# A change to a kernel

A Trainium2 kernel in Tile. Each change is traced through the code before it is run; then its result is given, and at the end why.

## The inputs

From the reference program:

~~~python
D_MODEL = 1024
BATCH = 1
SEQ = 128
DEPTH = 2
DEC_BATCH = 1
DEC_SEQ = 1024
PAST_LEN = 128
GRID_W = 64
N_HEADS = 8
N_KV_HEADS = 2
HEAD_DIM = 64
ATTN_WIDTH = N_HEADS * HEAD_DIM
KV_WIDTH = N_KV_HEADS * HEAD_DIM
CONV_WIDTH = D_MODEL // 4
CONV_GROUPS = 4
CONV_KSIZE = 31
HYENA_WIDTH = D_MODEL // 4
HYENA_ORDER = 2
HYENA_SHORT = 3
HYENA_POS_BANDS = 16
HYENA_POS_DIM = 1 + 2 * HYENA_POS_BANDS
HYENA_FILTER_HIDDEN = 64
HYENA_MIN_DECAY = math.log(1e-2) / 1.5
HYENA_MAX_DECAY = math.log(1e-2) / 0.3
MIX_WIDTH = ATTN_WIDTH + CONV_WIDTH + HYENA_WIDTH
IN_WIDTH = ATTN_WIDTH + 2 * KV_WIDTH + 2 * CONV_WIDTH + (HYENA_ORDER + 1) * HYENA_WIDTH
IN_SPLITS = (ATTN_WIDTH, ATTN_WIDTH + KV_WIDTH, ATTN_WIDTH + 2 * KV_WIDTH,
             ATTN_WIDTH + 2 * KV_WIDTH + 2 * CONV_WIDTH)
FFN_DIM = 2816
FFN_KSIZE = 3
ROPE_BASE = 10000.0
NORM_EPS = 1e-6
Q_BLOCK = 128
kernel_name = "hybrid_conv_gqa_hyena_prefix_dit_step"
~~~

The reference program's inputs, by name, type and shape:

~~~text
x_prompt: float32 [1, 128, 1024]
x_sample: float32 [1, 1024, 1024]
cache_k: float32 [1, 2, 128, 2, 64]
cache_v: float32 [1, 2, 128, 2, 64]
c: float32 [1, 1024]
c_ctx: float32 [1024]
norm1: float32 [2, 1024]
norm2: float32 [2, 1024]
w_mod: float32 [2, 1024, 6144]
b_mod: float32 [2, 6144]
w_in: float32 [2, 1024, 2048]
q_norm: float32 [2, 64]
k_norm: float32 [2, 64]
conv_dw_w: float32 [2, 31, 256]
conv_dw_b: float32 [2, 256]
conv_gn_w: float32 [2, 256]
conv_gn_b: float32 [2, 256]
conv_pw_w: float32 [2, 256, 256]
conv_pw_b: float32 [2, 256]
hy_short_w: float32 [2, 3, 768]
hy_short_b: float32 [2, 768]
hy_f_w1: float32 [2, 33, 64]
hy_f_b1: float32 [2, 64]
hy_f_w2: float32 [2, 64, 64]
hy_f_b2: float32 [2, 64]
hy_f_w3: float32 [2, 64, 1024]
hy_f_b3: float32 [2, 1024]
hy_freq: float32 [2, 64]
hy_bias: float32 [2, 2, 256]
w_o: float32 [2, 1024, 1024]
ffn_w_up: float32 [2, 1024, 5632]
ffn_dw_w: float32 [2, 3, 5632]
ffn_dw_b: float32 [2, 5632]
ffn_w_down: float32 [2, 2816, 1024]
final_norm: float32 [1024]
~~~

## The kernel

This version passes the check below. Parts that the changes do not touch are left out, as marked.

~~~python
import math
from contextlib import ExitStack
import numpy as np
import concourse.bass as bass
import concourse.tile as tile
from concourse import mybir
F32 = mybir.dt.float32
F32R = mybir.dt.float32r
AF = mybir.ActivationFunctionType
ALU = mybir.AluOpType
AX = mybir.AxisListType
DM = 1024
NP = 128
L = 1024
NT = NP + L
DEPTH = 2
EPS = 1e-6
SQH = math.sqrt(0.5)
SEG = [(0, 384), (384, 768), (768, 1152)]
PARTS = {0: [(0, 0, 128), (1, 128, 384)], 1: [(1, 384, 768)], 2: [(1, 768, 1152)]}
# ... lines 21 to 26 stand in the diff
    hi = np.ldexp(np.round(m * 4096.0) / 4096.0, e)
    lo = a - hi
    m, e = np.frexp(lo)
    lo = np.ldexp(np.round(m * 4096.0) / 4096.0, e)
# ... lines 31 to 37 left out
        th = math.pi * ((2 * k + 1) * (8 * p + r) % 4096) / 2048.0
# ... lines 39 to 52 left out
        o.append(np.concatenate([x[0] for x in h] + [x[1] for x in h], axis=1))
    c["dfte"] = np.stack(o)
    th = math.pi * ((2 * k + 1) * p % 512) / 256.0
# ... lines 56 to 58 left out
    z, win = [], []
# ... lines 60 to 67 left out
    ws = win[1].reshape(128, 8, 256)
# ... lines 69 to 71 left out
    cs = np.zeros((128, 2, L), np.float32)
# ... lines 73 to 75 left out
        cs[d, 0] = cs[d + 64, 0] = np.cos(ang)
        s = np.sin(ang)
        cs[d, 1] = cs[d + 64, 1] = -s if d % 32 < 16 else s
# ... lines 79 to 88 left out
class Kern:
    def __init__(self, ctx, tc, ins, outs, dbg=None):
        self.tc, self.nc, self.i, self.o = tc, tc.nc, ins, outs
        self.dbg = dbg or {}
        self.one = ctx.enter_context(tc.tile_pool(name="one", bufs=1))
        self.wp = ctx.enter_context(tc.tile_pool(name="wp", bufs=2))
# ... lines 95 to 100 stand in the diff
    def ring(self, ctx, name, m, t, side=None):
        r = {}
        if m:
            r["m"] = self.pool(ctx, name + "m", m, side)
        r["t"] = self.psum(ctx, name + "t", t, side)
        return r
    def psum(self, ctx, name, bufs, side=None):
        return ctx.enter_context(self.tc.tile_pool(name=name, bufs=bufs, space=bass.MemoryType.PSUM, side=side, reuse_waits="tile"))
    def use(self, r):
        self.r = r
    def stream(self, gen, r):
        while True:
            old, self.r = self.r, r
            try:
                x = next(gen, Kern)
            finally:
                self.r = old
            if x is Kern:
                return
            yield x
    def pool(self, ctx, name, bufs, side=None):
        return ctx.enter_context(self.tc.tile_pool(name=name, bufs=bufs, side=side, reuse_waits="tile"))
    def M(self, name, dt=F32):
# ... lines 124 to 129 stand in the diff
        return self.sm.tile(shape, dt, tag=name, name=name, bufs=bufs)
    def dram(self, shape, name):
# ... lines 132 to 136 left out
    def act(self, out, in_, f=AF.Identity, **k):
        return self.nc.scalar.activation(out, in_, f, **k)
    def tt(self, out, a, b, op, eng=None):
        return (eng or self.nc.vector).tensor_tensor(out, a, b, op=op)
    def add(self, out, a, b, eng=None):
        return self.tt(out, a, b, ALU.add, eng)
    def sub(self, out, a, b, eng=None):
        return self.tt(out, a, b, ALU.subtract, eng)
    def mul(self, out, a, b, eng=None):
        return self.tt(out, a, b, ALU.mult, eng)
    def stt(self, out, a, s, b, op0, op1, eng=None):
        return (eng or self.nc.vector).scalar_tensor_tensor(out, a, s, b, op0=op0, op1=op1)
    def hilo(self, hi, lo, src, hi_eng="act", lo_eng=None):
        if hi_eng == "act":
            self.nc.scalar.copy(hi, src)
        else:
            hi_eng.tensor_copy(hi, src)
        self.tt(lo, src, hi.bitcast(F32), ALU.subtract, lo_eng)
    def mm(self, out, l, r, start, stop):
        self.nc.tensor.matmul(out, l, r, start=start, stop=stop)
    def mm3(self, out, lh, ll, rh, rl, start, stop):
        self.mm(out, lh, rh, start, False)
        self.mm(out, lh, rl, False, False)
        self.mm(out, ll, rh, False, stop)
    def tr(self, out, in_):
        n = in_.shape[0]
        self.nc.tensor.transpose(out, in_, self.ident[:n, :n])
    def wload(self, src):
        nc = self.nc
        raw = self.wp.tile([128, 512], F32, tag="wr", name="wraw", bufs=3)
# ... lines 167 to 194 stand in the diff
        cst = self.one.tile([128, 260], F32, name="cst")
        nc.sync.dma_start(cst[:], i["cst"])
        self.ident, self.blk, self.sel, self.inv1k = cst[:, :128], cst[:, 128:256], cst[:, 256:258], cst[:, 258:260]
        self.eps = self.one.tile([128, 2], F32, name="eps")
# ... lines 199 to 207 left out
        self.modT = [self.one.tile([128, 2, 48], F32, name=f"mod{l}") for l in range(DEPTH)]
        self.aff = [self.one.tile([128, 2, 2, 8], F32, name=f"aff{l}") for l in range(DEPTH)]
# ... lines 210 to 222 left out
        self.g2D = self.dram([2, 128, 1153], "g2D")
        self.mixD = [self.dram([2, 8, 128, NT], f"mixD{l}") for l in range(DEPTH)]
        self.qD = self.dram([4, 2, 128, L], "qD")
        self.kD = self.dram([2, 128, NT], "kD")
        self.vD = self.dram([128, 9, 2, 128], "vD")
        self.qpD = self.dram([4, 128, 128], "qpD")
# ... lines 229 to 235 stand in the diff
            ws = []
            for k in range(k0, k0 + n):
                w = wm.tile([128, 2048], F32, tag="wm", name="wmod")
# ... lines 239 to 241 left out
            t = self.T("modp")
            for k, w in enumerate(ws):
# ... lines 244 to 250 stand in the diff
            yield
        t2 = self.T("modt")
# ... lines 253 to 259 left out
        for which, bank, off, nv in ((0, 0, 8, V_N1), (1, 2, 32, V_N2)):
            if bank == b:
                for c in range(2):
# ... lines 263 to 276 stand in the diff
        t = self.A("rms")
        for j in range(3):
            self.mm(t[:, 2 * j : 2 * j + 2], acc[:, a + 128 * j : a + 128 * j + 128], self.inv1k, True, True)
        sd = self.small([128, 3], "sd")
        self.act(sd[:], t[:, 0:6].rearrange("p (a b) -> p a b", b=2)[:, :, 0], AF.Sqrt, bias=self.eps[:, 0:1])
        rr = self.small([128, 3], "rr")
        nc.vector.reciprocal(rr[:], sd[:])
        R = self.A("rmsb")
# ... lines 285 to 304 stand in the diff
        for x in xs:
            for j in range(0, x.shape[-1], 128):
                self.mm(t[:, 2 * n : 2 * n + 2], x[:, j : j + 128], self.sel, True, True)
                n += 1
        return t[:, : 2 * n].rearrange("p (n e) -> p n e", e=2)
    def bcast64(self, r, n0, n1, name):
        R = self.A(name)
        for j in range(n0, n1):
            for u in range(2):
                self.mm(R[64 * u : 64 * u + 64, 128 * (j - n0) : 128 * (j - n0) + 128],
                        r[:, j, u : u + 1].to_broadcast([128, 64]), self.ident, True, True)
        return R
# ... lines 317 to 347 left out
    def filt_taps(self, l, o, r, eng):
# ... lines 349 to 360 left out
        eo = self.M("eo")
# ... lines 362 to 368 stand in the diff
        class f:
            p = fp
            hid = fp.tile([65, NT], F32, tag="fhid", name="fhid", bufs=1)
            w3, hb = {}, {}
        self.f = f
        nc.gpsimd.memset(f.hid[64:65, :], 1.0)
        nc.sync.dma_start(f.hid[0:64, :], self.hidD[64 * l : 64 * l + 64, :])
        for o in range(2):
            f.w3[o] = fp.tile([65, 512], F32, tag="fw3", name="fw3", bufs=1)
            nc.sync.dma_start(f.w3[o][:], self.i["hyw3"][l, o])
            f.hb[o] = fp.tile([1, 256], F32, tag="fhb", name="fhb", bufs=1)
            nc.sync.dma_start(f.hb[o][:], self.i["hybias"][l, o])
            yield from self.filt_one(l, o, eng or nc.vector)
            self.filt_prompt(l, o, eng)
            yield
    def filt_one(self, l, o, eng):
        nc, f = self.nc, self.f
        xs = {}
# ... lines 387 to 421 left out
        (s2, _), (_, d2) = sd(2, (0, 1))
# ... lines 423 to 426 left out
        E1, E3 = two("fE13")
# ... lines 428 to 430 left out
        (s1r, d1r), (s1i, d1i) = sd(1, (0, 1))
        yield
# ... lines 433 to 440 stand in the diff
        self.sub(C, d1i, d1r, eng)
        self.sub(B, d3i, d3r, eng)
# ... lines 443 to 446 left out
        def v(x):
            return x.rearrange("p (c x) -> p c x", c=2)
# ... lines 449 to 463 stand in the diff
    def filt_prompt(self, l, o, eng=None):
# ... lines 465 to 467 left out
        F = f.p.tile([128, 768], F32R, tag="fm", name="fmt", bufs=2)
        nc.gpsimd.dma_start(F[:, :512], self.i["dftp"][0])
        for half in range(2):
# ... lines 471 to 480 left out
        raw = self.hs.tile([128, 1156], F32, tag="raw", name="raw", bufs=1)
# ... lines 482 to 488 left out
        z = self.hs.tile([128, 1156], F32, tag="zs", name="zs", bufs=3)
# ... lines 490 to 539 left out
        X = self.T("xp")
# ... lines 541 to 547 left out
        def v(x):
            return x.rearrange("p (c x) -> p c x", c=2)
# ... lines 550 to 562 left out
    def hy_conv(self, l, o):
        nc = self.nc
        eng = nc.gpsimd
# ... lines 566 to 574 left out
        def part(F, n, r):
            t = self.T("ft")
            uh, ul = self.u[r]
            for c in range(2):
                j = 128 * (2 * n + c)
                self.mm3(t[:, 256 * c : 256 * c + 256], F[:, j : j + 128], F[:, 512 + j : 640 + j], uh, ul, True, True)
            return t
# ... lines 582 to 605 left out
        O0, O2 = two("o02")
# ... lines 607 to 609 left out
        A, C, B, D = (t[:, 256 * k : 256 * k + 256] for k in range(4))
# ... lines 611 to 663 left out
        V, W = two("vw")
# ... lines 665 to 679 left out
        for n in range(4):
# ... lines 681 to 694 left out
            F = self.hq.tile([128, 1024], F32R, tag="fm", name="imat", bufs=2)
# ... lines 696 to 703 left out
    def hyena(self, l, za, zb):
# ... lines 705 to 720 left out
        self.mul(m[:, 0:256], t[:, 0:256], self.load_g1(4))
        self.up = self.hq.tile([128, 512], F32R, tag="up", name="up", bufs=1)
# ... lines 723 to 736 stand in the diff
                t2 = self.T("y2t")
# ... lines 738 to 747 left out
        t2 = self.T("yp2t")
# ... lines 749 to 754 left out
    def mix_out(self, l, c, x, a, b):
        nc = self.nc
        for p in range(0, b - a, 512):
            n = min(512, b - a - p)
            h, lo = self.M("mh", F32R), self.M("ml", F32R)
            self.hilo(h[:, :n], lo[:, :n], x[:, p : p + n])
# ... lines 761 to 798 stand in the diff
        self.nc.sync.dma_start(self.qpD[j], ms[0][:, 0:128])
        for s in range(3):
            self.rope_out(l, ms[s], s, lambda p, a, b: self.qD[j, p, :, a:b])
    def do_k(self, l, ts):
        nc = self.nc
        ms = self.normed(ts, self.vec[l][:, V_KN : V_KN + 1], 1.0 / 64, self.eps[:, 0:1])
        nc.sync.dma_start(self.kpD[:], ms[0][:, 0:128])
# ... lines 806 to 812 stand in the diff
        nc.sync.dma_start(self.kD[1, :, L:NT], lo[:, :128].bitcast(F32))
    def do_v(self, l, ts):
        nc = self.nc
        def put(src, c, n):
# ... lines 817 to 819 left out
            for k in range(n):
                self.hilo(y[:, k, :, 0, :], y[:, k, :, 1, :], z[:, k])
# ... lines 822 to 829 stand in the diff
        for g in ((0,), (1, 2, 3, 4), (5, 6, 7, 8)):
            t = self.A("vt")
# ... lines 832 to 842 left out
        nc.sync.dma_start(m[:, :128], self.i["cv"][l])
        put(m[:, :128], 8, 1)
# ... lines 845 to 890 stand in the diff
                    z = self.short(l, m - 10, ts)
                    keep[m] = z
                    if m == 11:
                        bg = self.stream(self.hyena(l, keep[10], keep[11]), hyr)
# ... lines 895 to 908 left out
                else:
                    self.do_glu(l, m - 6, keep[m + 2], ts)
# ... lines 911 to 957 stand in the diff
        for g in range(2):
            t = kp.tile([128, 128], F32, tag=f"kp{g}", name="kpt")
# ... lines 960 to 964 left out
        for j in range(4):
# ... lines 966 to 985 left out
            m = self.M("ppm")
            nc.scalar.copy(m[:, :256], t[:, :256])
# ... lines 988 to 1001 stand in the diff
            Q.append((a, b))
        yield Q
        for half in range(2):
            for a, b in Q:
                mx = self.small([128, 4], "mx")
                for k in range(4):
                    S = self.sp.tile([128, 3, 512], F32, tag="S", name="S")
# ... lines 1009 to 1011 left out
                    nc.vector.tensor_reduce(mx[:, k : k + 1], S[:, :, :384], op=ALU.max, axis=AX.XY)
                    if k == 3:
# ... lines 1014 to 1023 stand in the diff
        pend, acc = [], {}
        def drain(n):
            while len(pend) > n:
# ... lines 1027 to 1049 stand in the diff
                    P = ap.tile([128, 1024], F32, tag="p", name="p", bufs=2)
# ... lines 1051 to 1086 stand in the diff
        for c in range(2):
            u = cp.tile([128, 158 + 1054], F32, tag=f"u{c}", name="cu")
# ... lines 1089 to 1100 left out
        xh, xl = [], []
# ... lines 1102 to 1144 left out
    def phase3(self, l, bgf):
        nc = self.nc
# ... lines 1147 to 1176 stand in the diff
    def free_x(self):
        self.xs.close()
    def phase4(self, l):
# ... lines 1180 to 1186 stand in the diff
            fp = self.pool(ctx, f"fp{l}", 1)
            pd = [fp.tile([128, 1156], F32, tag=f"pd{k}", name="pd") for k in range(2)]
# ... lines 1189 to 1261 left out
                    self.nc.sync.dma_start(self.o["y"][:, c, a:b], m[:, :384])
        self.free_x()
# ... lines 1264 to 1290 stand in the diff
                yield from self.mod(l, b, wm, 2)
        def mods1(wm):
# ... lines 1293 to 1299 stand in the diff
        self.phase2(1, mods1)
        self.phase3(1, None)
        self.phase4(1)
        self.final()
def _pack(x):
# ... lines 1305 to 1329 left out
    def pieces(w, m):
# ... lines 1331 to 1337 stand in the diff
    a["ckT"] = x["cache_k"][0].transpose(0, 2, 3, 1).reshape(DEPTH, 128, 128)
    a["cv"] = x["cache_v"][0].reshape(DEPTH, 128, 128)
# ... lines 1340 to 1356 left out
def build(tc, ins, outs, dbg=None):
# ... lines 1358 to 1371 left out
~~~

## The check

Each version is built for the chip and then run in the instruction-level simulator with its race detector on. The run must end, and the outputs must be finite and agree with the reference within bounds. A version can fail by a data race, a semaphore race, a deadlock, NaN or inf, wrong values, a read of memory that it has not written, or a refusal by the build. The simulator fills memory that was never written with NaN and refuses most reads of bytes that still belong to an earlier tile. Tile gives a tile its slot at its first write; tiles of one tag take their slots in the order in which the code first writes them, while other ready work may be reordered; a deadlock over slots is found when the kernel is built.

## Change 1, to the kernel above

~~~diff
--- before.py
+++ after.py
@@ -21,6 +21,7 @@
 V_N1, V_N2, V_BMOD, V_QN, V_KN, V_CW, V_CB, V_GW, V_GB, V_PB = 0, 8, 16, 64, 65, 66, 128, 130, 132, 134
 V_SW, V_SB, V_FW, V_FB, V_FN, NV = 136, 154, 160, 292, 336, 344
 PAIRS = [(0, 4), (2, 6), (1, 3), (5, 7)]
+MIX = [6, 7, 4, 5, 0, 1, 2, 3]
 def _split(a):
     a = np.asarray(a, np.float64)
     m, e = np.frexp(a)
@@ -95,6 +96,7 @@
         self.sm = ctx.enter_context(tc.tile_pool(name="sm", bufs=2))
         self.dp = ctx.enter_context(tc.tile_pool(name="dp", bufs=1, space=bass.MemoryType.DRAM))
         self.n = 0
+        self.wl_eng = tc.nc.gpsimd
     def uid(self):
         self.n += 1
         return self.n
@@ -124,6 +126,8 @@
         return self.r["m"].tile([128, 512], dt, tag="m", name=name)
     def T(self, name):
         return self.r["t"].tile([128, 512], F32, tag="t", name=name)
+    def N(self, name, tag, bufs, dt=F32):
+        return self.np.tile([128, 384], dt, tag=tag, name=name, bufs=bufs)
     def A(self, name):
         return self.r.get("a", self.r["t"]).tile([128, 512], F32, tag="t", name=name)
     def small(self, shape, name, dt=F32, bufs=2):
@@ -167,28 +171,37 @@
         wh = self.wp.tile([128, 512], F32R, tag="wh", name="whi", bufs=3)
         wl = self.wp.tile([128, 512], F32R, tag="wl", name="wlo", bufs=3)
         nc.sync.dma_start(raw[:], src)
-        self.hilo(wh[:], wl[:], raw[:])
+        self.hilo(wh[:], wl[:], raw[:], lo_eng=self.wl_eng)
         return wh, wl
     def wqueue(self, srcs, ahead=2, prio=600):
         q, got, pos = list(srcs), [], [0]
-        def get():
+        def get(more=ahead):
             k = pos[0]
             pos[0] += 1
-            while len(got) < min(len(q), k + 1 + ahead):
+            while len(got) < min(len(q), k + 1 + more):
                 with self.tc.high_priority(offset=prio):
                     got.append(self.wload(q[len(got)]))
             w, got[k] = got[k], None
             return w
         return get
-    def dense(self, w, xh, xl, name, segs=SEG):
-        ts = [self.T(name) for _ in segs]
-        for h in range(2):
-            wh, wl = w()
-            for t, (a, b) in zip(ts, segs):
-                for k in range(4):
-                    c = 4 * h + k
-                    self.mm3(t[:, : b - a], wh[:, 128 * k : 128 * k + 128], wl[:, 128 * k : 128 * k + 128],
-                             xh[c][:, a:b], xl[c][:, a:b], c == 0, c == 7)
+    def dense(self, w, xh, xl, name, by_seg=False, order=range(8)):
+        ts = [self.T(name) for _ in SEG]
+        def part(h, wh, wl, t, a, b):
+            for k in range(4):
+                n = 4 * h + k
+                c = order[n]
+                self.mm3(t[:, : b - a], wh[:, 128 * k : 128 * k + 128], wl[:, 128 * k : 128 * k + 128],
+                         xh[c][:, a:b], xl[c][:, a:b], n == 0, n == 7)
+        if by_seg:
+            ws = [w(), w(1)]
+            for t, (a, b) in zip(ts, SEG):
+                for h in range(2):
+                    part(h, *ws[h], t, a, b)
+        else:
+            for h in range(2):
+                wp = w()
+                for t, (a, b) in zip(ts, SEG):
+                    part(h, *wp, t, a, b)
         return ts
     def setup(self):
         nc, i = self.nc, self.i
@@ -229,7 +242,6 @@
         self.kpD = self.dram([128, 128], "kpD")
         self.vpD = self.dram([128, 128], "vpD")
         self.uD = self.dram([2, 128, NT], "uD")
-        self.acc = self.one.tile([128, NT], F32, name="acc")
     def mod(self, l, b, wm, n):
         nc, m = self.nc, None
         for k0 in range(0, 8, n):
@@ -244,7 +256,7 @@
                 for q in range(4):
                     self.mm(t[32 * q : 32 * q + 32, :], self.cpad[:, k0 + k, :], w[:, 512 * q : 512 * q + 512], k == 0, k == n - 1)
             if m is None:
-                m = self.small([128, 512], "modm", bufs=1)
+                m = wm.tile([128, 512], F32, tag="modm", name="modm", bufs=1)
                 nc.scalar.copy(m[:], t[:])
             else:
                 self.add(m[:], m[:], t[:])
@@ -263,14 +275,14 @@
                     self.stt(self.aff[l][:, which, c, :], self.modT[l][:, c, off : off + 8], 1.0, v[:, nv : nv + 8],
                              ALU.add, ALU.mult)
         yield
-    def rms_acc(self, acc, c, x, seg):
+    def rms_acc(self, acc, c, x, seg, eng=None):
         a, b = seg
         if c == 0:
             self.act(acc[:, a:b], x[:, a:b], AF.Square)
         else:
             m = self.M("sq")
             self.act(m[:, : b - a], x[:, a:b], AF.Square)
-            self.add(acc[:, a:b], acc[:, a:b], m[:, : b - a])
+            self.add(acc[:, a:b], acc[:, a:b], m[:, : b - a], eng)
     def rms_bcast(self, acc, seg):
         nc = self.nc
         a, b = seg
@@ -285,20 +297,22 @@
         for j in range(3):
             self.mm(R[:, 128 * j : 128 * j + 128], rr[:, j : j + 1].to_broadcast([128, 128]), self.ident, True, True)
         return R
-    def norm_mod(self, l, which, x, acc, hh, hl, bg=None):
-        sh = 0 if which == 0 else 24
+    def norm_mod(self, l, which, x, acc, hh, hl):
+        nc, sh = self.nc, 0 if which == 0 else 24
         for s, (a, b) in enumerate(SEG):
             R = self.rms_bcast(acc, (a, b))
             for c in range(8):
-                m = self.M("nt")
+                m = self.N("nt", "nw", 5)
                 self.mul(m[:, : b - a], x(c, a, b), R[:, : b - a])
                 for cond, u, v in PARTS[s]:
-                    self.act(m[:, u - a : v - a], m[:, u - a : v - a], AF.Identity,
-                             scale=self.aff[l][:, which, cond, c : c + 1], bias=self.modT[l][:, cond, sh + c : sh + c + 1])
-                self.hilo(hh[c][:, a:b], hl[c][:, a:b], m[:, : b - a])
+                    y = m[:, u - a : v - a]
+                    A, B = self.aff[l][:, which, cond, c : c + 1], self.modT[l][:, cond, sh + c : sh + c + 1]
+                    if c % 2 == 0:
+                        self.act(y, y, AF.Identity, scale=A, bias=B)
+                    else:
+                        nc.gpsimd.tensor_scalar(y, y, A, B, op0=ALU.mult, op1=ALU.add)
+                self.hilo(hh[c][:, a:b], hl[c][:, a:b], m[:, : b - a], lo_eng=nc.gpsimd if c % 4 == 3 else None)
                 self.dump(f"h{which}{l}", m[:, : b - a], lambda d: d[:, c, a:b])
-                if c % 4 == 3 and bg is not None:
-                    next(bg, None)
     def sums64(self, xs, t=None, n0=0):
         t = self.A("s64") if t is None else t
         n = n0
@@ -362,7 +376,7 @@
         self.add(eo[:, 0:256], h[:, 0:256], h[:, 256:512], eng)
         self.sub(eo[:, 256:512], h[:, 0:256], h[:, 256:512], eng)
         x = f.p.tile([128, 1024], F32R, tag="fe", name="eos", bufs=2)
-        self.hilo(x[:, 0:512], x[:, 512:1024], eo[:], lo_eng=eng)
+        self.hilo(x[:, 0:512], x[:, 512:1024], eo[:])
         return x
     def filt(self, l, fp, eng=None):
         nc = self.nc
@@ -433,8 +447,8 @@
         (s3r, d3r), (s3i, d3i) = sd(3, (0, 1))
         yield
         O0, O2 = s1r, s1i
-        self.add(O0, s1r, s3r, eng)
-        self.sub(O2, s1i, s3i, eng)
+        self.add(O0, s1r, s3r)
+        self.sub(O2, s1i, s3i)
         A, B = self.M("fA")[:], self.M("fB")[:]
         C, D = d1i, d3r
         self.add(A, d1r, d1i, eng)
@@ -449,15 +463,15 @@
         for n, (E, X, sc) in enumerate(((E0, O0, 1.0), (E2, O2, 1.0))):
             t = f.p.tile([128, 1024], F32, tag="fb", name="fK", bufs=7)
             k = t[:].rearrange("p (c u x) -> p c u x", c=2, u=2)
-            self.add(k[:, :, 0, :], v(E), v(X), eng)
-            self.sub(k[:, :, 1, :], v(E), v(X), eng)
+            self.add(k[:, :, 0, :], v(E), v(X))
+            self.sub(k[:, :, 1, :], v(E), v(X))
             nc.sync.dma_start(self.khD[l][o, n], t[:])
             self.dump(f"khat{l}{o}", t[:], lambda d: d[n])
         for n, sc in ((2, SQH), (3, -SQH)):
             t = f.p.tile([128, 1024], F32, tag="fb", name="fK", bufs=7)
             k = t[:].rearrange("p (c u x) -> p c u x", c=2, u=2)
-            self.stt(k[:, :, 0, :], v(A), sc, v(E1), ALU.mult, ALU.add, eng)
-            self.stt(k[:, :, 1, :], v(C), sc, v(E3), ALU.mult, ALU.add, eng)
+            self.stt(k[:, :, 0, :], v(A), sc, v(E1), ALU.mult, ALU.add)
+            self.stt(k[:, :, 1, :], v(C), sc, v(E3), ALU.mult, ALU.add)
             nc.sync.dma_start(self.khD[l][o, n], t[:])
             self.dump(f"khat{l}{o}", t[:], lambda d: d[n])
         yield
@@ -723,14 +737,15 @@
         self.hilo(self.up[:, 0:256], self.up[:, 256:512], m[:, 0:256])
         self.u = u2
         yield
-        g2 = []
-        for c in range(2):
-            g = self.hs.tile([128, 1156], F32, tag="zs", name="g2", bufs=3)
-            nc.sync.dma_start(g[:, :1153], self.g2D[c])
-            g2.append(g)
-        out = [self.hs.tile([128, NT], F32, tag="raw" if c == 0 else "zs", name="hyo", bufs=1 if c == 0 else 3) for c in range(2)]
+        g2, out = [], []
         for y in self.hy_conv(l, 1):
             if y is not None:
+                if not g2:
+                    for c in range(2):
+                        g = self.hs.tile([128, 1156], F32, tag="zs", name="g2", bufs=3)
+                        nc.sync.dma_start(g[:, :1153], self.g2D[c])
+                        g2.append(g)
+                        out.append(self.hs.tile([128, NT], F32, tag="zs" if c else "raw", name="hyo", bufs=3 if c else 1))
                 n, t = y
                 m = self.M("y2")
                 nc.scalar.copy(m[:], t[:])
@@ -761,38 +776,35 @@
             nc.sync.dma_start(self.mixD[l][0, c, :, a + p : a + p + n], h[:, :n].bitcast(F32))
             nc.sync.dma_start(self.mixD[l][1, c, :, a + p : a + p + n], lo[:, :n].bitcast(F32))
         self.dump(f"mix{l}", x, lambda d: d[:, c, a:b])
-    def rope(self, x, a, b, hi, lo):
-        nc, n = self.nc, b - a
-        sh = self.M("sh")
+    def rope_out(self, l, x, s, dst):
+        nc, g = self.nc, self.nc.gpsimd
+        o, (a, b) = (128, (0, 256)) if s == 0 else (0, ((256, 640), (640, 1024))[s - 1])
+        n = b - a
+        x = x[:, o : o + n]
+        sh, hi, lo = (self.N(t, "rp", 6, dt) for t, dt in (("sh", F32), ("rh", F32R), ("rl", F32R)))
         nc.vector.stream_shuffle(sh[:, :n], x, [(k + 16) % 32 for k in range(32)])
-        t, g = self.M("rt"), nc.gpsimd
-        self.mul(t[:, :n], x, self.cs[:, a:b], g)
+        self.mul(x, x, self.cs[:, a:b], g)
         self.mul(sh[:, :n], sh[:, :n], self.cs[:, L + a : L + b], g)
-        self.add(t[:, :n], t[:, :n], sh[:, :n])
-        self.hilo(hi, lo, t[:, :n])
-    def rope_out(self, l, x, s, dst):
-        o, (a, b) = (128, (0, 256)) if s == 0 else (0, ((256, 640), (640, 1024))[s - 1])
-        hi, lo = self.M("rh", F32R), self.M("rl", F32R)
-        n = b - a
-        self.rope(x[:, o : o + n], a, b, hi[:, :n], lo[:, :n])
-        self.nc.sync.dma_start(dst(0, a, b), hi[:, :n].bitcast(F32))
-        self.nc.sync.dma_start(dst(1, a, b), lo[:, :n].bitcast(F32))
+        self.add(x, x, sh[:, :n])
+        self.hilo(hi[:, :n], lo[:, :n], x)
+        nc.sync.dma_start(dst(0, a, b), hi[:, :n].bitcast(F32))
+        nc.sync.dma_start(dst(1, a, b), lo[:, :n].bitcast(F32))
     def normed(self, ts, w, scale, eps):
-        nc, ms, sq = self.nc, [], []
-        for t in ts:
-            m = self.M("nsq")
-            self.act(m[:, :384], t[:, :384], AF.Square)
-            sq.append(m[:, :384])
-        for t in ts:
-            m = self.M("nw")
-            self.act(m[:, :384], t[:, :384], AF.Copy, scale=w)
+        nc, ms = self.nc, []
+        t2 = self.A("s64")
+        for s, t in enumerate(ts):
+            q = self.N("nsq", "nsq", 2)
+            self.act(q[:], t[:, :384], AF.Square)
+            m = self.N("nw", "nw", 5)
+            self.act(m[:], t[:, :384], AF.Copy, scale=w)
             ms.append(m)
+            view = self.sums64([q], t2, 3 * s)
         sd = self.small([128, 9, 2], "nsd")
-        self.act(sd[:], self.sums64(sq), AF.Sqrt, scale=scale, bias=eps)
+        self.act(sd[:], view, AF.Sqrt, scale=scale, bias=eps)
         nc.vector.reciprocal(sd[:], sd[:])
         for s in range(3):
             R = self.bcast64(sd, 3 * s, 3 * s + 3, "nr")
-            self.mul(ms[s][:, :384], ms[s][:, :384], R[:, :384])
+            self.mul(ms[s][:], ms[s][:], R[:, :384])
         return ms
     def do_q(self, l, j, ts):
         ms = self.normed(ts, self.vec[l][:, V_QN : V_QN + 1], 1.0, self.eps[:, 1:2])
@@ -806,7 +818,7 @@
         nc.sync.dma_start(self.o["nk"][l], ms[0][:, 0:128])
         for s in range(3):
             self.rope_out(l, ms[s], s, lambda p, a, b: self.kD[p, :, a:b])
-        m, hi, lo = self.M("ck"), self.M("ckh", F32R), self.M("ckl", F32R)
+        m, hi, lo = self.N("ck", "rp", 6), self.N("ckh", "rp", 6, F32R), self.N("ckl", "rp", 6, F32R)
         nc.sync.dma_start(m[:, :128], self.i["ckT"][l])
         self.hilo(hi[:, :128], lo[:, :128], m[:, :128])
         nc.sync.dma_start(self.kD[0, :, L:NT], hi[:, :128].bitcast(F32))
@@ -822,8 +834,8 @@
             nc.sync.dma_start(self.vD[:, c : c + n].rearrange("p b g e -> p (b g e)"), x[:, : 256 * n].bitcast(F32))
         ms = []
         for s in range(3):
-            m = self.M("vraw")
-            nc.scalar.copy(m[:, :384], ts[s][:, :384])
+            m = self.N("vraw", "nw", 5)
+            nc.scalar.copy(m[:], ts[s][:, :384])
             ms.append(m)
         nc.sync.dma_start(self.o["nv"][l], ms[0][:, 0:128])
         blocks = [(s, b) for s in range(3) for b in range(3)]
@@ -845,46 +857,46 @@
     def do_gate(self, ts):
         ms = []
         for t in ts:
-            m = self.gp.tile([128, 384], F32, tag="th", name="th", bufs=3)
+            m = self.N("th", "nw", 5)
             self.act(m[:], t[:, :384], AF.Tanh, scale=0.5)
             ms.append(m)
         return ms
     def do_glu(self, l, c, th, ta):
         for s, (a, b) in enumerate(SEG):
-            m = self.M("glu")
-            self.stt(m[:, :384], th[s][:], 1.0, ta[s][:, :384], ALU.add, ALU.mult)
-            self.nc.sync.dma_start(self.uD[c, :, a:b], m[:, :384])
+            self.stt(th[s][:], th[s][:], 1.0, ta[s][:, :384], ALU.add, ALU.mult)
+            self.nc.sync.dma_start(self.uD[c, :, a:b], th[s][:])
     def open_short(self):
         self.hctx = ExitStack()
         self.hs = self.pool(self.hctx, f"hs{self.uid()}", 1, "right")
     def phase1(self, l, x, pre):
         nc = self.nc
         with ExitStack() as ctx:
-            main = self.ring(ctx, f"p{l}", 6, 5)
-            main["a"] = self.psum(ctx, f"pa{l}", 1)
-            self.use(main)
             hp = self.pool(ctx, f"h{l}", 8)
             hh = [hp.tile([128, NT], F32R, tag="hh", name="hh") for _ in range(8)]
             hl = [hp.tile([128, NT], F32R, tag="hl", name="hl") for _ in range(8)]
-            cp = self.pool(ctx, f"cs{l}", 1)
-            self.gp = cp
-            self.cs = cp.tile([128, 2 * L], F32, tag="cs", name="cs")
-            order = [10, 11, 12, 13, 14, 15, 4, 5, 0, 1, 2, 3, 8, 6, 9, 7]
+            self.wl_eng = nc.gpsimd
+            main = self.ring(ctx, f"p{l}", 2, 4)
+            main["a"] = self.psum(ctx, f"pa{l}", 1)
+            self.use(main)
+            self.np = self.pool(ctx, f"np{l}", 1)
+            order = [10, 11, 12, 13, 14, 15, 4, 5, 0, 8, 6, 9, 7, 1, 2, 3]
             w = self.wqueue([self.i["w_in"][l, m, h] for m in order for h in range(2)])
-            self.norm_mod(l, 0, x, self.acc, hh, hl, pre)
+            self.norm_mod(l, 0, x, self.acc, hh, hl)
             if pre is None:
                 self.free_x()
                 self.open_short()
-            nc.sync.dma_start(self.cs[:], self.i["rope"])
             bg, keep, hyr = None, {}, None
             for m in order:
-                ts = self.dense(w, hh, hl, "win")
+                ts = self.dense(w, hh, hl, "win", m == 10)
                 if m == 11:
-                    for _ in pre or ():
-                        pass
                     if pre is not None:
+                        for _ in pre:
+                            pass
                         self.pctx.close()
-                    hyr = self.ring(self.hctx, f"y{l}", 3, 2, "right")
+                    cp = self.pool(ctx, f"cs{l}", 1)
+                    self.cs = cp.tile([128, 2 * L], F32, tag="cs", name="cs")
+                    nc.sync.dma_start(self.cs[:], self.i["rope"])
+                    hyr = self.ring(self.hctx, f"y{l}", 3, 3, "right")
                     self.hy = self.pool(self.hctx, f"hy{l}", 8, "right")
                     self.hq = self.pool(self.hctx, f"hq{l}", 1, "right")
                 if m >= 10:
@@ -911,47 +923,60 @@
                 if bg is None:
                     for _ in range(3):
                         next(pre, None) if pre is not None else None
+                elif m == 9:
+                    for _ in bg:
+                        pass
+                    self.hctx.close()
+                    self.open_attention(l)
+                    bg = self.maxes(0)
+                    self.first = next(bg)
                 else:
-                    for _ in range(3):
+                    for _ in range(4):
                         next(bg, None)
             for _ in bg:
                 pass
-            self.hctx.close()
+    def open_attention(self, l):
+        nc = self.nc
+        self.actx = ctx = ExitStack()
+        self.sp = self.psum(ctx, f"S{l}", 1, "right")
+        kp = self.pool(ctx, f"kv{l}", 1, "right")
+        self.K1, self.K2 = [], []
+        for g in range(2):
+            r = slice(64 * g, 64 * g + 64)
+            t = kp.tile([128, NT], F32R, tag=f"ka{g}", name="k1")
+            nc.sync.dma_start(t[0:64, :].bitcast(F32), self.kD[0, r, :])
+            nc.sync.dma_start(t[64:128, :].bitcast(F32), self.kD[1, r, :])
+            self.K1.append(t)
+            t = kp.tile([66, NT], F32R, tag=f"kb{g}", name="k2")
+            nc.gpsimd.memset(t[64:66, :].bitcast(F32), 1.0)
+            nc.sync.dma_start(t[0:64, :].bitcast(F32), self.kD[0, r, :])
+            self.K2.append(t)
+        self.qp = kp
+        self.cp = self.pool(ctx, f"cv{l}", 1, "right")
     def phase2(self, l, mods):
         nc = self.nc
         with ExitStack() as ctx:
+            wm = self.pool(ctx, f"wm{l}", 2)
             main = self.ring(ctx, f"g{l}", 5, 1)
             side = {"m": self.pool(ctx, f"gc{l}", 3), "t": main["t"]}
             self.use(main)
-            self.sp = self.psum(ctx, f"s{l}", 1)
-            kp = self.pool(ctx, f"kv{l}", 1)
-            K1, K2 = [], []
-            for g in range(2):
-                r = slice(64 * g, 64 * g + 64)
-                t = kp.tile([128, NT], F32R, tag=f"ka{g}", name="k1")
-                nc.sync.dma_start(t[0:64, :].bitcast(F32), self.kD[0, r, :])
-                nc.sync.dma_start(t[64:128, :].bitcast(F32), self.kD[1, r, :])
-                K1.append(t)
-                t = kp.tile([66, NT], F32R, tag=f"kb{g}", name="k2")
-                nc.gpsimd.memset(t[64:66, :].bitcast(F32), 1.0)
-                nc.sync.dma_start(t[0:64, :].bitcast(F32), self.kD[0, r, :])
-                K2.append(t)
-            V = kp.tile([128, 18, 6, 64], F32R, tag="v", name="vt")
+            self.sq = self.psum(ctx, f"s{l}", 1)
+            kp = self.pool(ctx, f"v{l}", 1)
+            V = self.V = kp.tile([128, 18, 4, 64], F32R, tag="v", name="vt")
             nc.gpsimd.memset(V[:, :, 1, :].bitcast(F32), 1.0)
-            nc.gpsimd.memset(V[:, :, 4, :].bitcast(F32), 0.0)
+            nc.gpsimd.memset(V[:, :, 3, :].bitcast(F32), 0.0)
             vD = self.vD[:].rearrange("p a b (u e) -> p (a b) u e", u=2)
-            for k, p in ((0, 0), (2, 0), (3, 1), (5, 1)):
-                nc.sync.dma_start(V[:, :, k, :].bitcast(F32), vD[:, :, p, :])
-            self.K1, self.K2, self.V = K1, K2, V
+            for p in range(2):
+                nc.sync.dma_start(V[:, :, 2 * p, :].bitcast(F32), vD[:, :, p, :])
             self.ap = self.pool(ctx, f"at{l}", 1)
-            bgs = [self.stream(self.prompt_attention(l, kp), side), self.stream(self.conv(l, ctx), side)]
+            bgs = [self.stream(self.prompt_attention(l, kp), side), self.stream(self.conv(l, self.cp), side)]
             if mods is not None:
-                wm = self.pool(ctx, f"wm{l}", 2)
                 bgs.append(self.stream(mods(wm), side))
             self.attention(l, bgs)
             for b in bgs:
                 for _ in b:
                     pass
+        self.actx.close()
     def prompt_attention(self, l, kp):
         nc = self.nc
         KP = []
@@ -988,14 +1013,18 @@
             t = self.T("avp")
             for hd in range(2):
                 self.mm(t[64 * hd : 64 * hd + 64, :128], VP[:, 64 * g : 64 * g + 64], m[:, 128 * hd : 128 * hd + 128], True, True)
+            if self.dbg:
+                x = self.M("dbg")
+                nc.scalar.copy(x[:, :128], t[:, :128])
+                t = x
             self.mix_out(l, j, t[:, :128], 0, 128)
             yield
     def maxes(self, j):
         nc, g, Q = self.nc, j // 2, []
         for u in range(2):
             r = slice(64 * u, 64 * u + 64)
-            a = self.ap.tile([128, L], F32R, tag="q1", name="q1", bufs=4)
-            b = self.ap.tile([66, L], F32R, tag="q2", name="q2", bufs=4)
+            a = self.qp.tile([128, L], F32R, tag="q1", name="q1", bufs=4)
+            b = self.qp.tile([66, L], F32R, tag="q2", name="q2", bufs=4)
             for k in range(2):
                 nc.sync.dma_start(a[64 * k : 64 * k + 64, :].bitcast(F32), self.qD[j, 0, r, :])
             nc.sync.dma_start(b[0:64, :].bitcast(F32), self.qD[j, 1, r, :])
@@ -1014,10 +1043,10 @@
                         n = self.small([128, 4, 2], "nmx", F32R)
                         nc.vector.tensor_scalar(n[:, :, 0], mx[:], -1.0, None, op0=ALU.mult)
                         self.stt(n[:, :, 1], mx[:], -1.0, n[:, :, 0].bitcast(F32), ALU.mult, ALU.subtract)
-                        t = self.T("mxt")
+                        t = self.sp.tile([128, 3, 512], F32, tag="S", name="mxt")
                         for k2 in range(4):
-                            self.tr(t[0:2, 128 * k2 : 128 * k2 + 128], n[:, k2, :].bitcast(F32))
-                        nc.scalar.copy(b[64:66, 512 * half : 512 * half + 512], t[0:2, :])
+                            self.tr(t[0:2, 0, 128 * k2 : 128 * k2 + 128], n[:, k2, :].bitcast(F32))
+                        nc.scalar.copy(b[64:66, 512 * half : 512 * half + 512], t[0:2, 0, :])
                     yield Q
     def attention(self, l, bgs):
         nc, ap, K1, K2, V = self.nc, self.ap, self.K1, self.K2, self.V
@@ -1027,23 +1056,21 @@
                 j, half, c, hi, lo = pend.pop(0)
                 g = j // 2
                 if c == 0:
-                    acc[0] = [self.sp.tile([128, 512], F32, tag=f"av{u}", name="av") for u in range(2)]
+                    acc[0] = [self.sq.tile([128, 512], F32, tag=f"av{u}", name="av") for u in range(2)]
                 for u in range(2):
                     o = acc[0][u]
-                    for k, (p, x) in enumerate(((0, hi), (3, hi), (0, lo))):
-                        w = V[:, 2 * c + g, p + u : p + u + 2, :].rearrange("p a e -> p (a e)")
+                    for k, (p, x) in enumerate(((0, hi), (2, hi), (0, lo))):
+                        w = V[:, 2 * c + g, p : p + 2, :].rearrange("p a e -> p (a e)")
                         self.mm(o[:], w, x[:, 512 * u : 512 * u + 512], c == 0 and k == 0, c == 8 and k == 2)
                 if c == 8:
                     self.finish(l, j, half, acc[0])
-        mg = self.maxes(0)
-        for Q in mg:
-            pass
+        Q = self.first
         for j in range(4):
             g = j // 2
             cur, mg, nxt = Q, self.maxes(j + 1) if j < 3 else iter(()), None
             for half in range(2):
                 for c in range(9):
-                    S = self.sp.tile([128, 2, 512], F32, tag="st", name="st")
+                    S = self.sq.tile([128, 2, 512], F32, tag="st", name="st")
                     for k, (K, n) in enumerate(((K1[g], 128), (K2[g], 66))):
                         for u in range(2):
                             self.mm(S[:, u, :], K[:n, 128 * c : 128 * c + 128], cur[u][k][:n, 512 * half : 512 * half + 512], k == 0, k == 1)
@@ -1051,36 +1078,35 @@
                     self.act(P[:], S[:].rearrange("p a b -> p (a b)"), AF.Exp)
                     hi = ap.tile([128, 1024], F32R, tag="ph", name="ph", bufs=4)
                     lo = ap.tile([128, 1024], F32R, tag="pl", name="pl", bufs=3)
-                    self.hilo(hi[:], lo[:], P[:], lo_eng=nc.gpsimd)
+                    self.hilo(hi[:], lo[:], P[:], lo_eng=None if c % 4 == 2 else nc.gpsimd)
                     nxt = next(mg, nxt)
                     pend.append((j, half, c, hi, lo))
                     drain(2)
                     for b in bgs:
-                        next(b, None)
+                        for _ in range(2 if 9 * half + c + 18 * j > 40 else 1):
+                            next(b, None)
             Q = nxt
             for Q in mg:
                 pass
         drain(0)
     def finish(self, l, j, half, av):
-        nc, X = self.nc, []
-        t = self.T("rs")
-        for u in range(2):
-            x = self.M("av")
-            nc.scalar.copy(x[:], av[u][:])
-            X.append(x)
-            for k in range(4):
-                self.mm(t[:, 8 * u + 2 * k : 8 * u + 2 * k + 2], x[:, 128 * k : 128 * k + 128], self.blk[:, 64 * (1 - u) : 64 * (1 - u) + 2], True, True)
-        rr = self.small([128, 4, 2], "rs")
-        nc.vector.reciprocal(rr[:], t[:, 0:16].rearrange("p (u k e) -> p k u e", u=2, k=4)[:, :, :, 0])
-        R = self.bcast64(rr, 0, 4, "orr")
+        nc = self.nc
+        O, S = self.M("av"), self.M("sums")
         for u in range(2):
             r = slice(64 * u, 64 * u + 64)
-            self.mul(X[0][r, :], X[u][r, :], R[r, :])
-        self.mix_out(l, j, X[0], 128 + 512 * half, 640 + 512 * half)
-    def conv(self, l, ctx):
+            nc.vector.tensor_copy(O[r, :], av[u][0:64, :])
+            nc.vector.tensor_copy(S[r, :], av[u][64:128, :])
+        t = self.T("rs")
+        for k in range(4):
+            for u in range(2):
+                self.mm(t[:, 4 * k + 2 * u : 4 * k + 2 * u + 2], S[:, 128 * k : 128 * k + 128], self.blk[:, 64 * u : 64 * u + 2], True, True)
+        rr = self.small([128, 4, 2], "rs")
+        nc.vector.reciprocal(rr[:], t[:, 0:16].rearrange("p (k u e) -> p k u e", u=2, k=4)[:, :, :, 0])
+        R = self.bcast64(rr, 0, 4, "orr")
+        self.mul(O[:], O[:], R[:])
+        self.mix_out(l, j, O, 128 + 512 * half, 640 + 512 * half)
+    def conv(self, l, cp):
         nc, v = self.nc, self.vec[l]
-        cp = self.pool(ctx, f"cv{l}", 1)
-        s = []
         pool = nc.gpsimd
         sm = 158
         acc = []
@@ -1147,30 +1173,30 @@
         self.xs = ExitStack()
         xp = self.pool(self.xs, f"x{l}", 1, "right")
         x = self.x = [xp.tile([128, NT], F32, tag=f"x{c}", name="xt") for c in range(8)]
+        self.acc = xp.tile([128, NT], F32, tag="acc", name="acc")
         with ExitStack() as ctx:
             self.use(self.ring(ctx, f"o{l}", 3, 6))
-            fr = None if bgf is None else self.ring(ctx, f"of{l}", 6, 2, "right")
-            mp = self.pool(ctx, f"mix{l}", 1)
             src = self.i["xT"] if l == 0 else self.xD
-            mh, ml = [], []
-            for c in range(8):
-                h, lo = mp.tile([128, NT], F32R, tag=f"mh{c}", name="mh"), mp.tile([128, NT], F32R, tag=f"ml{c}", name="ml")
-                nc.sync.dma_start(h[:].bitcast(F32), self.mixD[l][0, c])
-                nc.sync.dma_start(lo[:].bitcast(F32), self.mixD[l][1, c])
-                mh.append(h)
-                ml.append(lo)
+            mh, ml = {}, {}
+            for c in (3, 6, 7, 4, 5, 0, 1, 2):
+                mp = self.pool(ctx, f"mix{l}{c}", 1, "right")
+                mh[c], ml[c] = (mp.tile([128, NT], F32R, tag=t, name=t) for t in ("mh", "ml"))
+            for n, c in enumerate((6, 7, 4, 5, 0, 1, 2, 3)):
+                nc.sync.dma_start(mh[c][:].bitcast(F32), self.mixD[l][0, c])
+                nc.sync.dma_start(ml[c][:].bitcast(F32), self.mixD[l][1, c])
             for c in range(8):
                 nc.sync.dma_start(x[c][:], src[:, c])
+            fr = None if bgf is None else self.ring(ctx, f"of{l}", 5, 2)
             bg = iter(()) if bgf is None else self.stream(bgf(ctx), fr)
             w = self.wqueue([self.i["w_o"][l, m, h] for m in range(8) for h in range(2)])
             for m in range(8):
-                ts = self.dense(w, mh, ml, "wo")
+                ts = self.dense(w, mh, ml, "wo", order=MIX)
                 for s, (a, b) in enumerate(SEG):
                     for cond, u, v in PARTS[s]:
                         self.stt(x[m][:, u:v], ts[s][:, u - a : v - a], self.modT[l][:, cond, 16 + m : 17 + m], x[m][:, u:v], ALU.mult, ALU.add)
                     self.rms_acc(self.acc, m, x[m], (a, b))
                 self.dump(f"x1_{l}", x[m][:], lambda d: d[:, m])
-                for _ in range(2):
+                for _ in range(3):
                     next(bg, None)
             for _ in bg:
                 pass
@@ -1180,7 +1206,9 @@
         nc, v, x = self.nc, self.vec[l], self.x
         with ExitStack() as ctx:
             self.use(self.ring(ctx, f"c{l}", 4, 8))
+            self.wl_eng = nc.vector
             hp = self.pool(ctx, f"f{l}", 8)
+            self.np = self.pool(ctx, f"np4{l}", 1)
             hh = [hp.tile([128, NT], F32R, tag="hh", name="hh") for _ in range(8)]
             hl = [hp.tile([128, NT], F32R, tag="hl", name="hl") for _ in range(8)]
             self.norm_mod(l, 1, lambda c, a, b: x[c][:, a:b], self.acc, hh, hl)
@@ -1264,27 +1292,31 @@
     def run(self):
         nc = self.nc
         self.setup()
-        self.xs = ExitStack()
         def x0(c, a, b):
-            m = self.M("x0")
+            m = self.N("x0", "rp", 6)
             nc.sync.dma_start(m[:, : b - a], self.i["xT"][:, c, a:b])
             return m[:, : b - a]
         self.open_short()
         self.pctx = ExitStack()
-        fr = self.ring(self.pctx, "ff", 6, 2, "right")
+        fr = self.ring(self.pctx, "ff", 5, 3, "right")
         fp = self.pool(self.pctx, "fp0", 1, "right")
+        self.acc = fp.tile([128, NT], F32, tag="acc", name="acc")
         with ExitStack() as ctx:
             self.use(self.ring(ctx, "b", 4, 4))
             self.filter_mlp(self.pool(ctx, "f0", 1))
-            pre = self.stream(self.filt(0, fp), fr)
+            pre = self.stream(self.filt(0, fp, nc.gpsimd), fr)
+            md = self.mod(0, 0, self.pool(ctx, "wm", 7), 2)
+            next(md)
             xr = self.pool(ctx, "xr", 2)
             for c in range(8):
                 t = xr.tile([128, NT], F32, tag="x", name="xr")
                 nc.sync.dma_start(t[:], self.i["xT"][:, c])
                 for seg in SEG:
-                    self.rms_acc(self.acc, c, t, seg)
-            for _ in self.mod(0, 0, self.pool(ctx, "wm", 6), 8):
+                    self.rms_acc(self.acc, c, t, seg, nc.gpsimd)
                 next(pre, None)
+                next(md, None)
+            for _ in md:
+                pass
         self.phase1(0, x0, pre)
         def mods0(wm):
             for l, b in ((0, 1), (0, 2), (1, 0)):
@@ -1293,7 +1325,7 @@
             for b in (1, 2):
                 yield from self.mod(1, b, wm, 2)
         self.phase2(0, mods0)
-        self.phase3(0, lambda ctx: self.filt(1, self.pool(ctx, "fp1", 1, "right")))
+        self.phase3(0, lambda ctx: self.filt(1, self.pool(ctx, "fp1", 1), nc.gpsimd))
         self.phase4(0)
         x = self.x
         self.phase1(1, lambda c, a, b: x[c][:, a:b], None)
@@ -1331,7 +1363,7 @@
         return w.reshape(DEPTH, 2, 4, 128, m, 128).transpose(0, 4, 1, 3, 2, 5).reshape(DEPTH, m, 2, 128, 512)
     a["w_mod"] = x["w_mod"]
     a["w_in"] = pieces(x["w_in"], 16)
-    a["w_o"] = pieces(x["w_o"], 8)
+    a["w_o"] = pieces(x["w_o"].reshape(DEPTH, 8, 128, DM)[:, MIX].reshape(DEPTH, DM, DM), 8)
     a["w_up"] = pieces(x["ffn_w_up"], 44)
     a["w_dn"] = x["ffn_w_down"].reshape(DEPTH, 11, 2, 128, 4, 256).transpose(0, 1, 4, 3, 2, 5).reshape(DEPTH, 11, 4, 128, 512)
     a["pw"] = x["conv_pw_w"].reshape(DEPTH, 2, 128, 256).transpose(0, 2, 1, 3).reshape(DEPTH, 128, 512)
~~~

### Trace

1. The diff, in order.
- `MIX`, `wl_eng`, helper `N` on pool `np`; the lo half of `wload` moves to `wl_eng`.
- `get(more)`; `dense` gains `by_seg` and `order`; tags `wr`, `wh`, `wl` keep 3 slots.
- `acc` leaves `one` for `fp0` and `x{l}`; `modm` moves to `wm`.
- `norm_mod`: tag `nw` (5), GpSimd `tensor_scalar`.
- `filt_*`: some operations lose `eng` and stay on VectorE, `eng` becomes GpSimd.
- `hyena`: `g2` and `out` are made later (tags `zs`, `raw`).
- `rope_out`, `normed`, `do_k`, `do_v`, `do_gate`, `do_glu`: tags `rp` (6), `nsq` (2), `nw` (5), in-place updates.
- `phase1`: m ring 2, t ring 4, hyena t ring 3, new order, `cs` later, `open_attention` at m=9.
- `phase2`, `attention`, `finish`: `sp` and `sq` split, `V` has 4 planes, `Q = self.first`.
- `phase3`: one pool per mix chunk; `run`: rings, `mod(0, 0, ..., 2)`; `_pack`: `w_o` permuted.

2. PSUM banks; the Trainium skill ("PSUM — Partial Sum Buffer") gives 8 per partition. Start: `ff` 3 + `b` 4 = 7. Phase 1: 4 + 1 + `ff` 3 = 8. `self.pctx.close()` precedes `hyr` with 3, again 8. `self.hctx.close()` precedes `sp`, one `S` tile of 3 banks, again 8. Phase 2: `sp` 3 + `g` 1 + `st` 2 + `av0`, `av1` 2 = 8. Phase 3: 6 + 2. Every phase fits.

3. Pool nesting on the right side. Order: `hs`, `ff`, `fp0`; `pctx` closes first, then `y`, `hy`, `hq` join `hctx`. In layer 1 `self.free_x()` runs before `self.open_short()`. `actx` opens after `hctx.close()` and closes after phase 2's `with`. In phase 3 `fp1` and `of` are on the left. Each close removes the top pools.

4. Does `by_seg` exhaust the weight slots? m=10 is the first `dense`. `w()` with k=0 loads until len is 3: pieces 0, 1, 2. `w(1)` with k=1 wants 1+1+1 = 3, so nothing is loaded. Pieces 0 and 1 stay live, three slots suffice. At m=11, k=2 wants 5: pieces 3 and 4 wait for 0 and 1, whose matmuls are all traced. `more=1` closes the suspicion.

5. `order=MIX`. Packed chunk n of `w_o` is original chunk `MIX[n]`; `part` pairs weight column block n = 4h+k with `xh[order[n]]`. n=0 gives 6 with 6, n=4 gives 0 with 0, n=7 gives 3 with 3. `start` is `n == 0`, `stop` is `n == 7`. `mh`, `ml` are dictionaries with all 8 keys loaded.

6. Who writes `self.acc`? In `run`, `rms_acc` with c=0 writes the `fp0` tile by `AF.Square` for all three segments; `norm_mod` reads it before `pctx.close()` at m=11. Phase 3 makes a new tile in `xp`, written at m=0. Phase 1 of layer 1 reads `self.acc` before `free_x()`. The phase 4 writer and `final` are left out.

7. Engine legality. The Trainium skill ("GPSIMD Engine Reference") denies GpSimd any PSUM access. `wload` lo: `raw`, `wh`, `wl` are SBUF, and the passing attention code already writes an F32R lo from GpSimd. `norm_mod`: `y` is an `np` tile, `A` and `B` are SBUF pointer scalars of one dtype; the multiply with PSUM `R` stays on VectorE. `rms_acc` adds SBUF tiles. In `filt_taps`, `self.add(eo[:, 0:256], h[:, 0:256], h[:, 256:512], eng)` now runs on GpSimd; the allocation of `h` (lines 349 to 360) is left out, as are `sd`, `two` and `filt_prompt`'s use of `eng`. `A`, `B` and `eo` are `M` tiles, SBUF.

8. Tag `nw`, 5 slots. m=4: three `ms`; m=5: `vraw` 0, 1 take the free slots, the third waits for `do_k`'s first `ms`, already fully traced. m=8: three `th`, read at m=6 by `do_glu` in place and stored to `uD`; no other `nw` tile lies between. m=9 and m=7 repeat this. At most three are needed together.

9. Tag `rp`, 6 slots. `rope_out` takes `sh`, `hi`, `lo`; `x0` takes one per chunk. In `rope_out`, `self.mul(x, x, ...)` follows the shuffle that reads `x`, on another engine; Tile orders this write-after-read on the tile. For s=0 only columns 128:384 are overwritten, so the stores of `ms[0][:, 0:128]` to `qpD`, `kpD`, `nk` keep unrotated values. `cs` is loaded at m=11, first read at m=4.

10. `normed`. `t2` is the single `a` bank. s=0 writes columns 0:6, s=1 6:12, s=2 12:18, each matmul with start and stop, so nothing accumulates. `sums64` slices `x[:, j : j + 128]` of tile `q`, width 384, three matmuls. The last view is `[128, 9, 2]`, matching `sd`. The Sqrt read frees the bank before `bcast64` takes it.

11. Main m ring of 2. `do_v` still takes `M` tiles (`put`, the `cv` load); at least the source `m` and possibly one staging tile are live. Those lines, and `short`, are left out.

12. Early `maxes(0)`. `kD` is written at m=4 and `qD[0]` at m=0, both before m=9. `self.first = next(bg)` returns Q after the loads. The generator has 2·2·4 = 16 further yields; m=7, 1, 2, 3 take 4 each, and the final loop drains the rest. So rows 64:66 of `q2` are written for both halves and heads. It touches `qp`, `sp`, `small` only. `mxt` shares tag `S` with one slot: the previous `S` is released by its `tensor_reduce`, on which `n` depends anyway, and the next `S` waits for the `nc.scalar.copy`. No cycle forms.

13. `V`. `vD` as `(a b) u e` has 18 rows and planes hi, lo. Plane 0 = hi, 1 = ones, 2 = lo, 3 = zeros; all four are written. `p=0` gives [hi, ones], `p=2` gives [lo, zeros]. Each `av[u]` holds outputs on partitions 0:64 and sums on 64:128.

14. `finish`. `O[64u:64u+64]` receives `av[u][0:64]`, `S[64u:64u+64]` receives `av[u][64:128]`. For u=0 the `S` copy reads from 64 and writes at 0; for u=1 the `O` copy reads from 0 and writes at 64. Each copy has one input in PSUM and quadrant-aligned starts. The Trainium skill ("VectorE: DVE Perf Modes") restricts differing start quadrants for two SBUF inputs and lets input and output quadrants be tracked separately; a single PSUM input is outside that hazard. Both halves of `O` and `S` are written before use. `blk[:, 64u : 64u+2]` selects partitions of head u; the old code used `64*(1-u)` because the sums lay in the opposite half, with the same weight. Column 4k+2u matches `(k u e)`. `bcast64` puts head u on partitions 64u, as `O` has it. `self.mul(O, O, R)` has one PSUM input.

15. `conv`. The hunk removes `s = []`; whether the left-out body appends to `s` is not shown. `cp` comes from `actx`, live through phase 2.

16. `mod` with n=2 and 7 slots: `wmod` 8 KiB each, two needed at a time; `modm` has one slot, and each bank's generator finishes before the next. `x0` and `N` run only after `self.np` is set; phase 4 sets its own pool before `norm_mod`.

17. `hyena`. `g2` and `out` are made at the first real yield; tag `zs` holds g2[0], g2[1], out[1], three slots as before. SBUF totals cannot be formed from the printed lines; phase 1 drops 4 m slots, `th` and `acc`, gains 13 × 1.5 KiB, and opens the attention pools only after the hyena pools close.

18. Weighing. No printed line shows a race, a slot cycle, an unwritten read or a misplaced index. The open points are left-out lines: GpSimd operands in `filt`, the 2-slot m ring, SBUF space. The riskiest visible new access is the partition-shifted `nc.vector.tensor_copy(S[r, :], av[u][64:128, :])`, closed by the matching `self.blk[:, 64 * u : 64 * u + 2]`. The version should pass; a build refusal is the most likely alternative.

Verdict before the run: it passes the check (chance of passing: 62 in 100).

### Result

The version passed the check.

## Why change 1 passed

A near version deadlocked:

~~~text
DeadlockException: Deadlock detected!
Tile ckl_2541 (needed by I-2544, InstTensorTensor from kernel.py::143) is waiting for a slot of tag 'm' of pool 'p0m' (bufs=2); all of that tag's slots are held by ck_2539, ckh_2540.
Tile vt_2689 (needed by I-2690, InstMatmult from kernel.py::166) is waiting for a slot of tag 't' of pool 'pa0' (bufs=1); all of that tag's slots are held by vt_2684.
Tile nw_2944 (needed by I-2945, InstActivation from kernel.py::141) is waiting for a slot of tag 'nw' (without tag= or offset=, a tile's tag is its name) of pool 'np0' (bufs=4); all of that tag's slots are held by nw_2937, vraw_2677, vraw_2679, vraw_2681.
[cut]
~~~

From that version to this one (the hunks that bear on the fault; 18 others are left out):

~~~diff
--- before.py
+++ after.py
@@ -817,5 +819,5 @@
         for s in range(3):
             self.rope_out(l, ms[s], s, lambda p, a, b: self.kD[p, :, a:b])
-        m, hi, lo = self.M("ck"), self.M("ckh", F32R), self.M("ckl", F32R)
+        m, hi, lo = self.N("ck", "rp", 6), self.N("ckh", "rp", 6, F32R), self.N("ckl", "rp", 6, F32R)
         nc.sync.dma_start(m[:, :128], self.i["ckT"][l])
         self.hilo(hi[:, :128], lo[:, :128], m[:, :128])
~~~

The tightest place is the main `m` ring of phase 1, cut from 6 slots to 2 by `main = self.ring(ctx, f"p{l}", 2, 4)`. Code that needs three `M` tiles at once cannot be scheduled in that pool. `do_k` needs three: `hilo` ends in `self.tt(lo, src, hi.bitcast(F32), ALU.subtract, lo_eng)`, which reads `ck` and `ckh` while it first writes `ckl`.

The rule comes from the code and the message: a tile gets its slot at its first write, and a slot is freed only after its tile's last access. In the near version the three tiles were `self.M("ck")`, `self.M("ckh", F32R)`, `self.M("ckl", F32R)`. The message shows `ckl_2541` waiting on pool `p0m` (bufs=2), held by `ck_2539` and `ckh_2540`, whose reader is the waiting subtract itself. The same `self.M` line stood in the original kernel, where the 6 slots protected it.

This version moves the three tiles to `self.N("ck", "rp", 6)` and its two companions: 3 tiles on 6 slots, whose earlier holders from `rope_out` finish without them. The waits of `vt_2689` and `nw_2944` likely follow from the first, since `do_v` runs next, but its allocations in `put` and the `cv` load are left out and the message is cut. The message also shows tag `nw` with 4 slots where this version has 5; three `nw` tiles are the most that `normed` or `do_v` holds together, so that difference is not shown to be a second fault. The deadlock was found at build, so no program existed. This version on a chip: not run.

The trace in hindsight. No single step decided it. The trace missed the line that keeps the 2-slot `m` ring safe: step 11 flagged the ring but named only `do_v` and `short`, and step 9 omitted the three `do_k` tiles on `rp`. Step 18 ranked the partition-shifted copy riskiest instead.

Step 8 claims too much in "the third waits for `do_k`'s first `ms`": two of the 5 slots are free as it says, since the `nt` tiles are released before the three `ms` are written, but the third `vraw` takes whichever `ms` slot is released first; no wait on the first `ms` is fixed.

Steps 6, 7, 11, 15 and 17 rested on left-out lines. The pass settles them for build and simulator: GpSimd operands in `filt`, the ring in `do_v`, the removed `s = []`, SBUF space.

To carry over. When a change lowers the `bufs` of a shared tag, list every remaining allocation on that tag and count the tiles one instruction needs together; a `hilo` with source, hi and lo as three separate tiles on one tag needs three slots.
